# A change to a kernel

A Trainium2 kernel in Tile. Each change is traced through the code before it is run; then its result is given, and at the end why.

## The inputs

From the reference program:

~~~python
D_MODEL = 1024
BATCH = 1
SEQ = 1024
DEPTH = 1
M_HEADS = 4
M_V_DIM = 128
M_QK_DIM = 64
M_CHUNK = 64
A_HEADS = 8
A_HEAD_DIM = 64
WINDOWS = (128, 512, 2048)
DILATIONS = (1, 4, 16)
ROT_DIM = A_HEAD_DIM // 4
ROPE_THETA = 500000.0
MIX_WIDTH = M_HEADS * M_V_DIM + A_HEADS * A_HEAD_DIM
IN_SPLITS = (M_HEADS * M_QK_DIM, M_HEADS * M_QK_DIM, M_HEADS * M_V_DIM, M_HEADS * M_V_DIM,
             4 * M_HEADS, A_HEADS * A_HEAD_DIM, A_HEADS * A_HEAD_DIM, A_HEADS * A_HEAD_DIM)
IN_COLS = sum(IN_SPLITS)
D_FF = 2816
N_MOD = 9
HALF_STEP = 0.5
EPS = 1e-6
NEG_INF = -1e30
DEPTH_2 = 2
HEAD_DIM = 64
ATTN_W = D_MODEL // 2
N_Q_HEADS = ATTN_W // HEAD_DIM
N_KV_HEADS = N_Q_HEADS // 4
GQA_GROUP = N_Q_HEADS // N_KV_HEADS
KV_W = N_KV_HEADS * HEAD_DIM
CONV_W = D_MODEL // 4
CONV_HEADS = CONV_W // HEAD_DIM
CONV_K = 3
FFT_W = D_MODEL // 4
FFT_GROUP_DIM = 64
FFT_GROUPS = FFT_W // FFT_GROUP_DIM
MIX_W = ATTN_W + CONV_W + FFT_W
IN_W = sum(IN_SIZES)
GRID_W = 64
def setup_inputs(seed=0):
    out = dict(first_inputs(seed))
    for name, value in second_inputs(seed + 1).items():
        if name != "x":
            out[name + "_2"] = value
    return out
def setup_inputs(seed=0):
    import zlib
    import numpy as np
    out = dict(_drawn_inputs(seed))
    spreads = {}
    factors = {'g_ffn1': 8.0,
     'g_mix': 7.952,
     'g_q': 8.0,
     'g_k': 8.0,
     'g_mh': 51.436,
     'g_ffn2': 8.0,
     'g_final': 2.763,
     'b_ada_2': 8.0,
     'q_gain_2': 8.0,
     'k_gain_2': 8.0,
     'ln_b_2': 3.898}
    for name, (base, spread) in spreads.items():
        noise = np.random.default_rng([zlib.crc32(name.encode()), seed]).standard_normal(out[name].shape)
        drawn = base * np.exp(spread * noise) if base else spread * noise
        out[name] = __import__('jax').numpy.asarray(drawn.astype(out[name].dtype))
    for name, factor in factors.items():
        out[name] = (out[name] * factor).astype(out[name].dtype)
    return out
~~~

## The kernel

This version passes the check below. Parts that the changes do not touch are left out, as marked.

~~~python
import math
from contextlib import ExitStack
import numpy as np
import concourse.bass as bass
import concourse.tile as tile
from concourse import mybir
from concourse._compat import with_exitstack
F32 = mybir.dt.float32
F32R = mybir.dt.float32r
BF = mybir.dt.bfloat16
AF = mybir.ActivationFunctionType
OP = mybir.AluOpType
AX = mybir.AxisListType
PSUM = bass.MemoryType.PSUM
DRAM = bass.MemoryType.DRAM
P = 128
T = 1024
HT = 512
NK = 8
DFF = 2816
NFF = DFF // P
EPS = 1e-6
LN_EPS = 1e-5
ALPHA = 4 ** 0.25
BIG = 3.0e38
NEG = -1.0e30
LOG1, LOG2 = -3.1948089599609375e-05, 0.693115234375
EXPLOG = "natural_log_exp_and_others"
SILU = "silu_and_others"
HALVES = (slice(0, HT), slice(HT, T))
VEC = {}
def _vec_layout():
    at = 0
    for name, n in (("c", 8), ("b_ada", 72), ("g_ffn1", 8), ("g_mix", 8), ("g_ffn2", 8), ("g_final", 8),
                    ("g_mh", 4), ("g_q", 1), ("g_k", 1), ("gate_bias", 1), ("c_2", 8), ("b_ada_2", 48),
                    ("q_gain_2", 2), ("k_gain_2", 2), ("conv_w_2", 12), ("ln_g_2", 16), ("ln_b_2", 16)):
        VEC[name] = (at, n)
        at += n
    return at
NVEC = _vec_layout()
class Pipe:
    def __init__(self):
        self.live, self.side = [], []
    def step(self):
        self.live = [g for g in self.live if next(g, self) is not self]
    def start(self, g):
        if next(g, self) is not self:
            self.live.append(g)
    def aside(self, items, rate=1.0):
        self.side.append(Stream(items, rate))
    def go(self, g, parts=1):
        self.step()
        self.start(g)
        for i in range(parts):
            if i:
                self.step()
            for f in self.side:
                f.feed(self)
    def beside(self):
        for f in self.side:
            f.feed(self)
    def flush(self):
        side, self.side = self.side, []
        for f in side:
            self.run(f.items())
    def until(self, done):
        idle = 0
        while not done():
            idle = 0 if self.live else idle + 1
            assert idle < 64, "waits for ever"
            self.step()
            for f in self.side:
                f.feed(self)
    def drain(self):
        self.flush()
        while self.live:
            self.step()
    def weave(self, main, *streams, drain=True):
        def feed():
            for f in list(streams) + self.side:
                f.feed(self)
# ... lines 82 to 93 left out
        if drain:
            for f in streams:
                self.run(f.items())
    def run(self, items):
        for g in items:
            if callable(g):
                while not g():
                    assert self.live, "waits for ever"
                    self.step()
            else:
                self.go(g)
class Stream:
    def __init__(self, it, rate):
        self.it, self.rate, self.due, self.held = iter(it), rate, 0.0, None
    def feed(self, pipe):
        self.due = min(self.due + self.rate, 1 + self.rate)
        while self.due >= 1:
            g = self.held or next(self.it, None)
            self.held = None
            if g is None:
                break
            if callable(g):
                if not g():
                    self.held = g
                    break
                continue
            pipe.start(g)
            self.due -= 1
    def items(self):
        if self.held:
            yield self.held
        yield from self.it
class Weights:
    def __init__(self, b, views, dve=False):
        self.b, self.views, self.dve = b, views, dve
        self.load = b.fetch_w
        self.stg, self.w = [], []
    def fetch(self, n):
        while len(self.stg) < min(n, len(self.views)):
            self.stg.append(self.load(*self.views[len(self.stg)]))
    def split(self, n):
        while len(self.w) < min(n, len(self.views)):
            self.fetch(len(self.w) + 1)
            i = len(self.w)
            self.w.append(self.b.split_w(self.stg[i], self.dve))
            self.stg[i] = None
    def begin(self, n=1):
        self.fetch(n + 2)
        self.split(n)
    def get(self, i, ahead=1):
        self.split(i + 1)
        if ahead:
            self.fetch(i + 3 + ahead)
            self.split(i + 1 + ahead)
        return self.w[i]
class Build:
    NU = 43
    NH = 14
    NA = 4
    NE = 6
    R1, R2, R3, R4, R5, R6 = 0.5, 2.6, 0.5, 1.3, 0.4, 1.0
    def __init__(self, ctx, tc, a, taps=None, stop=None):
        self.tc, self.nc, self.a, self.taps, self.stop = tc, tc.nc, a, taps or {}, stop
        self.S = ctx.enter_context(tc.tile_pool(name="sb", bufs=1))
        self.PS = ctx.enter_context(tc.tile_pool(name="pp", bufs=1, space=PSUM))
        self.D = ctx.enter_context(tc.tile_pool(name="dr", bufs=1, space=DRAM))
        self.epoch = None
        self.epoch_ins = []
        self.preload = None
        self.pipe = Pipe()
        self.ready = set()
    def U(self, dt=F32, shape=(P, T), name="u"):
        return self.S.tile(list(shape), dt, name=name, tag="u", bufs=self.NU)
    def pair(self, name="pair"):
        return self.U(F32R, (P, 2, HT), name)
    def half(self, dt=F32, name="hf"):
        return self.S.tile([P, HT], dt, name=name, tag="hf", bufs=self.NH)
    def small(self, shape, dt=F32, name="small", bufs=1):
        return self.S.tile(list(shape), dt, name=name, tag=name, bufs=bufs)
    def ps(self, shape=(P, HT), dt=F32):
        return self.PS.tile(list(shape), dt, name="ps", tag="ps", bufs=8)
    def dram(self, shape, name):
        return self.D.tile(list(shape), F32, name=name, tag=name, bufs=1)
    def use_set(self, name):
        if self.epoch == name:
            return
        ins = self.nc.scalar.preload_act_table_set(name)
        for i in self.epoch_ins:
            self._after(ins.ins, i)
        if self.preload is not None and not self.epoch_ins:
            self._after(ins.ins, self.preload)
        self.epoch, self.preload, self.epoch_ins = name, ins.ins, []
    def _after(self, ins, dep):
        self.tc.add_manual_dep(ins, dep.name, mybir.DependencyInfo(
            mybir.DependencyClass.NoSync, mybir.DependencyReason.DATA), reason="table set")
    def act(self, out, in_, func, **kw):
        self.use_set(SILU if func == AF.Silu else EXPLOG)
        i = self.nc.scalar.activation(out, in_, func, **kw)
        self._after(i.ins, self.preload)
        self.epoch_ins.append(i.ins)
    def copy(self, out, in_, scale=1.0):
        self.nc.scalar.activation(out, in_, AF.Copy, scale=scale)
    def recip(self, out, in_):
        self.act(out, in_, AF.Ln)
        self.act(out, out, AF.Exp, scale=-1.0)
    def sigmoid(self, out, in_):
        self.act(out, in_, AF.Exp, scale=-1.0)
        self.act(out, out, AF.Ln, bias=1.0)
        self.act(out, out, AF.Exp, scale=-1.0)
    def rsqrt(self, out, in_, scale, eps_col):
        self.act(out, in_, AF.Ln, bias=self.eps[:, eps_col:eps_col + 1], scale=scale)
        self.act(out, out, AF.Exp, scale=-0.5)
    def split(self, src, hi, lo, dve=False):
        if dve:
            self.nc.vector.tensor_copy(hi, src)
        else:
            self.copy(hi, src)
        self.nc.vector.tensor_tensor(lo, src, hi.bitcast(F32), OP.subtract)
    def lows(self, lo, e, hi, pool=False):
        eng = self.nc.gpsimd if pool else self.nc.vector
        eng.tensor_tensor(lo, e, hi.bitcast(F32), OP.subtract)
    def load(self, dst, src):
        self.nc.sync.dma_start(dst.bitcast(F32) if dst.dtype == F32R else dst, src)
    def store(self, dst, src):
        self.nc.sync.dma_start(dst, src.bitcast(F32) if src.dtype == F32R else src)
    def fetch_w(self, view, kk, cc):
        s = self.U(F32, (P, kk, cc), "stg")
        self.load(s, view)
        return s
    def fetch_rows(self, w, blocks):
        s = self.U(F32, (P, len(blocks), w.shape[2]), "stg")
        at = 0
        while at < len(blocks):
            n = 1
            while at + n < len(blocks) and blocks[at + n] == blocks[at] + n:
                n += 1
            self.load(s[:, at:at + n], w[:, blocks[at]:blocks[at] + n])
            at += n
        return s
    def split_w(self, s, dve=False):
        hi = self.U(F32R, s.shape, "wh")
        lo = self.U(F32R, s.shape, "wl")
        self.split(s, hi, lo, dve)
        return hi, lo
    def cols(self, w, starts):
        v = w.rearrange("(k p) n -> p k n", p=P)
        return Weights(self, [(v[:, :, c:c + P], v.shape[1], P) for c in starts])
    def gemm(self, ps, w, col, H, h, parts=1, ks=None):
        n = len(H)
        mm = self.nc.tensor.matmul
        for k in ks or range(n):
            wh, wl = (t[:, k, col:col + P] for t in w)
            rh, rl = H[k][h][:, 0], H[k][h][:, 1]
            mm(ps, wh, rh, start=k == 0, stop=False)
            mm(ps, wh, rl, start=False, stop=False)
            mm(ps, wl, rh, start=False, stop=k == n - 1)
            if k < n - 1 and (k + 1) * parts % n == 0:
                yield
    def new_h(self, n=NK):
        return [[None, None] for _ in range(n)]
    def whole(self, H, h):
        return lambda: (id(H), h) in self.ready
    def consts(self):
        nc, a = self.nc, self.a
        self.idr = self.small([P, P], F32R, name="ident")
        self.ident = self.idr.bitcast(F32)
        f = self.half(name="identf")
        nc.sync.dma_start(f[:, :P], a["c_ident"])
        nc.vector.tensor_copy(self.idr, f[:, :P])
        self.vec = self.small([P, NVEC], name="vec")
        nc.sync.dma_start(self.vec, a["vec"])
        self.onesr = self.small([P, P], F32R, name="ones")
        self.ones = self.onesr.bitcast(F32)
        nc.vector.memset(self.ones, 1.0)
        self.bd = self.small([P, P], F32R, name="bd")
        bd = self.bd.bitcast(F32)
        nc.vector.memset(bd, 0.0)
        nc.vector.memset(bd[0:64, 0:64], 1.0)
        nc.vector.memset(bd[64:128, 64:128], 1.0)
        self.eps = self.small([P, 2], name="eps")
        nc.vector.memset(self.eps[:, 0:1], EPS)
        nc.vector.memset(self.eps[:, 1:2], LN_EPS)
        self.zeror = self.small([P, P], F32R, name="zeror")
        nc.vector.memset(self.zeror.bitcast(F32), 0.0)
        self.alt = self.small([P, 2], F32R, name="alt")
        alt = self.small([P, 2], name="altf")
        nc.sync.dma_start(alt, a["c_alt"])
        nc.vector.tensor_copy(self.alt, alt)
        self.mod = self.small([P, 72], name="mod")
        self.mod2 = self.small([P, 48], name="mod2")
        self.coef = self.small([P, 64], name="coef")
    def v(self, name, i=None):
        at, n = VEC[name]
        return self.vec[:, at:at + n] if i is None else self.vec[:, at + i:at + i + 1]
    def load_x(self, h):
        nc = self.nc
        x = self.a["x"].rearrange("o (t p) f -> p (o t) f", p=P)
        if h == 0:
            self.X = [self.U(name="x") for _ in range(NK)]
        xin, r = [self.U(name="xin") for _ in range(4)], self.small([P, 4], name="rx", bufs=2)
        for t in range(4):
            self.load(xin[t], x[:, 4 * h + t, :])
# ... lines 296 to 343 left out
        def load(q):
            t = self.U(F32, (P, 2, 512), "adaw")
            self.load(t, w[c0 // HT][:, 2 * q:2 * q + 2])
            return t
# ... lines 348 to 371 left out
        for _ in range(late):
# ... lines 373 to 376 left out
        for _ in range(late):
# ... lines 378 to 381 left out
    def add_sq(self, acc, x, first):
        if first:
            self.nc.scalar.activation(acc, x, AF.Square)
        else:
            sq = self.half(name="sq")
            self.nc.scalar.activation(sq, x, AF.Square)
            self.nc.vector.tensor_tensor(acc, acc, sq, OP.add)
    def parts(self, x):
        p = [self.half(F32R, name="sp") for _ in range(2)]
        self.split(x, *p)
        return p
    def total2(self, p, ones):
        ps = self.ps()
        for i in range(2):
            self.nc.tensor.matmul(ps, ones, p[i], start=i == 0, stop=i == 1)
        return ps
    def total(self, acc):
        ps = self.ps()
        self.nc.tensor.matmul(ps, self.ones, acc, start=True, stop=True)
        return ps
    def modulate(self, t, s, H, k, h):
        H[k][h] = p = self.pair("H")
        self.nc.scalar.activation(p[:, 0], t, AF.Identity, bias=s)
        self.nc.vector.scalar_tensor_tensor(p[:, 1], t, s, p[:, 0].bitcast(F32), OP.add, OP.subtract)
# ... lines 406 to 446 left out
    SEVEN = (("a11", "b11", "x"), ("a12", "b21", "y"), ("s2", "t2", "x"), ("s1", "t1", "z"), ("s3", "t3", "x"),
             ("s4", "b22", "z"), ("a22", "t4", "x"))
    SUMS = {-1: ("s1", "a21", "a22", OP.add), 0: ("s2", "s1", "a11", OP.subtract),
            2: ("s3", "a11", "a21", OP.subtract), 3: ("s4", "a12", "s2", OP.subtract)}
    LAG = 4
# ... lines 452 to 456 left out
        def fetch(i):
            if i < len(pairs):
                r = [self.fetch_w(*view(pairs[i], o)) for o in range(2)]
                for o in range(2):
                    for q in range(2):
                        Wr[i, f"a{o + 1}{q + 1}"] = r[o].rearrange("p k c -> p (k c)")[:, HALVES[q]]
        def sums(n):
            for d, (name, a, b, op) in self.SUMS.items():
                if (n - d) % 7 == 0 and 0 <= (n - d) // 7 < len(pairs):
                    i = (n - d) // 7
                    Wr[i, name] = t = self.half(name="ws")
                    nc.gpsimd.tensor_tensor(t, Wr[i, a], Wr[i, b], op)
        def prep(n):
            sums(n)
            if 0 <= n < len(seq):
                i, j = seq[n]
                W[n] = p = self.pair("W")
                self.split(Wr[i, self.SEVEN[j][0]], p[:, 0], p[:, 1])
                if j == 2:
                    fetch(i + 2)
# ... lines 477 to 511 left out
    def ffn(self, H, X, XD, wgu, wdown, gate, fill, done, late, squares=True, begin=False):
# ... lines 513 to 515 left out
        G = len(groups)
        act, order, views = {}, {}, []
        AD = self.dram([NFF, 2, 2, P, HT], "act")
        def use(key, *view):
            order[key] = len(views)
            views.append(view)
# ... lines 522 to 527 left out
        def gu(f, h, ahead=2, parts=1):
            pg, pu = self.ps(), self.ps()
            yield from self.gemm(pg, ws.get(order[f, 0], ahead), 0, H, h, parts)
            if parts > 1:
                yield
            yield from self.gemm(pu, ws.get(order[f, 1], ahead), 0, H, h, parts)
            yield
            yield from swiglu(f, h, pg, pu)
        def spill(f, h, e):
            p = self.pair("act")
            self.split(e, p[:, 0], p[:, 1])
            if f in kept:
                act[f, h] = p
            else:
                self.store(AD[f, h].rearrange("s p n -> p s n"), p)
        def swiglu(f, h, pg, pu):
            e = self.half(name="e")
            self.act(e, pg, AF.Silu)
            nc.vector.tensor_tensor(e, e, pu, OP.mult)
            yield
            spill(f, h, e)
        def gu_start(f):
            w, p = [ws.get(order[f, o], 2 if f == o == 0 else 1) for o in range(2)], [self.ps(), self.ps()]
            for ks in range(4), range(4, NK):
                for o in range(2):
                    yield from self.gemm(p[o], w[o], 0, H, 0, 1, ks)
                yield
            yield from swiglu(f, 0, *p)
# ... lines 556 to 570 left out
        def fetch_act(g, h):
            for f in groups[g]:
                if f not in kept:
                    act[f, h] = p = self.pair("act")
                    self.load(p, AD[f, h].rearrange("s p n -> p s n"))
        def out(g, m, h, acc=None):
            A = [[act[f, 0], act[f, 1]] for f in groups[g]]
            ps = self.ps()
            yield from self.gemm(ps, wd.get(4 * g + m // 2), (m % 2) * P, A, h)
            yield
            x = X[m][:, HALVES[h]]
            nc.vector.scalar_tensor_tensor(x, ps, gate[:, m:m + 1], x, OP.mult, OP.add)
            if acc is not None:
                self.add_sq(acc, x, m == 0)
# ... lines 585 to 602 left out
        B = {}
# ... lines 604 to 609 left out
        def ready():
            for h in range(2):
                pipe.go(gu(n - 1, h, 0, 4), 8)
            pipe.until(lambda: (id(H), "combined") in self.ready)
        rest = list(range(n, NFF))
        def beside(i):
            if i % 14 == 8 and i < 105:
                fill()
            if i == 7 * len(rest) - 4:
                wd.fetch(1)
            if i == 7 * len(rest) - 1:
                wd.split(1)
        self.products(rest, lambda f, o: (wgu[o * NFF + f], NK, P), B, post, beside, ready)
        def load_x(k):
            if k < NK:
                X[k] = self.U(name="x")
                self.load(X[k], XD[k * P:(k + 1) * P])
# ... lines 627 to 649 left out
    def spill_heads(self, D, m, h, p):
        for e in range(2):
            self.store(D[2 * m + e].rearrange("(s p) n -> p s n", s=2)[:, :, HALVES[h]], p[64 * e:64 * e + 64])
# ... lines 653 to 678 left out
    def keep_post(self, ps, m, h, D):
        t = self.half(name="keep")
        self.copy(t, ps)
        yield
        self.store(D[m * P:(m + 1) * P, HALVES[h]], t)
    def mixer_proj(self, H):
        nc, a, pipe = self.nc, self.a, self.pipe
        D = self.dr = {}
        for n in ("aq", "ak"):
            D[n] = self.dram([8, P, T], n)
        for n in ("mq", "mk"):
            D[n] = self.dram([4, P, T], n)
        for n in ("mv", "mo", "av"):
            D[n] = self.dram([512, T], n)
        tiles = [("gate", 0, 12)]
        for n, s, c in (("mq", 0, 2), ("mk", 2, 2), ("mv", 4, 4), ("mo", 8, 4)):
            tiles += [(n, m, s + m) for m in range(c)]
        for m in range(4):
            tiles += [(n, m, s + m) for n, s in (("aq", 13), ("ak", 17), ("av", 21))]
        ws = Weights(self, [(a["w_in"][s], NK, P) for _, _, s in tiles])
        ws.begin()
        yield
        z = self.U(name="gz")
        cos, sin = self.U(name="cos"), self.U(name="sin")
        gq = self.small([P, 1], name="gq1")
        shuf = [i ^ 8 for i in range(32)]
        def heads_post(ps, n, m, h):
            sc = 0.125 if n == "mk" else 1.0
            p = self.pair("mqk")
            self.copy(p[:, 0], ps, scale=sc)
            nc.vector.scalar_tensor_tensor(p[:, 1], ps, sc, p[:, 0].bitcast(F32), OP.mult, OP.subtract)
            yield
            self.spill_heads(D[n], m, h, p)
        def item(i, h, ahead=1, parts=1):
# ... lines 713 to 718 left out
            elif n in ("mq", "mk"):
                yield from heads_post(ps, n, m, h)
            elif n in ("mv", "av"):
                yield from self.keep_post(ps, m, h, D[n])
            elif n == "mo":
# ... lines 724 to 746 left out
        def second():
            self.load(cos, a["c_cos1"])
            self.load(sin, a["c_sin1"])
            nc.vector.tensor_scalar(gq, self.v("g_q"), 0.125, None, OP.mult)
            for i in range(9, len(tiles)):
                for h in range(2):
                    yield item(i, h)
        yield first
        yield second
    def gates(self, z):
        nc = self.nc
        yield
        L, F = self.U(name="gL"), self.U(name="gF")
# ... lines 760 to 777 left out
        nc.vector.tensor_tensor(F, F, M, OP.add)
        self.ucol = self.small([P, 8, 8], name="ucol")
        for b in range(2):
            ps = self.ps([P, 4, P])
# ... lines 782 to 788 left out
        D = self.dr
# ... lines 790 to 793 left out
    def mlstm_prep(self, heads):
        nc, D = self.nc, self.dr
        ld = self.load
        self.idd = self.small([P, P], F32R, name="idd")
        for i in range(2):
            r = slice(64 * i, 64 * i + 64)
            for j in range(2):
                nc.vector.tensor_copy(self.idd[r, 64 * j:64 * j + 64], self.ident[r, r])
        def load(hd):
            Q1, Q2, K = (self.U(F32R, name=n) for n in ("mQ1", "mQ2", "mK"))
            nc.gpsimd.memset(Q2[64:128].bitcast(F32), 0.0)
            ld(K, D["mk"][hd])
            ld(Q1[0:64], D["mq"][hd, 0:64])
            ld(Q1[64:128], D["mq"][hd, 0:64])
            ld(Q2[0:64], D["mq"][hd, 64:128])
            vt = self.U(name="mvt")
            self.load(vt, D["mv"][hd * P:(hd + 1) * P])
            VH, VL = self.U(F32R, (P, 8, P), name="mVH"), self.U(F32R, (P, 8, P), name="mVL")
            heads[hd] = Q1, Q2, K, vt, VH, VL
            yield
        def values(hd, b):
            vt, VH, VL = heads[hd][3:]
            ps = self.ps([P, 4, P])
            for j in range(4):
                s = (4 * b + j) * P
                nc.tensor.transpose(ps[:, j], vt[:, s:s + P], self.ident)
            yield
            self.split(ps, VH[:, 4 * b:4 * b + 4], VL[:, 4 * b:4 * b + 4])
            if b:
                self.ready.add(("mlstm", hd))
        for hd in range(4):
# ... lines 825 to 827 left out
    def mlstm(self, YD, heads):
        nc, D = self.nc, self.dr
        mm = nc.tensor.matmul
        tri = self.small([P, 2, P], name="tri")
        self.load(tri, self.a["c_tri"])
        cut, cutn = (self.small([P, 8], name=n) for n in ("mcut", "mcutn"))
        kw = self.small([P, 4, 8], name="mkw")
        def weights():
            for d, c in ((0, HT - 1), (1, HT)):
                r = slice(4 * d, 4 * d + 4)
                self.load(cutn[:, r], D["nM"][r, c:c + 1].rearrange("r c -> c r").to_broadcast([P, 4]))
            for _ in range(4):
                yield
            nc.vector.tensor_scalar(cut, cutn, -1.0, None, OP.mult)
            for d in range(2):
                r = slice(4 * d, 4 * d + 4)
                for j in range(4):
                    nc.vector.tensor_tensor(kw[:, j, r], self.ucol[:, 4 * d + j, r], cutn[:, r], OP.add)
            self.act(kw, kw, AF.Exp)
        def maxima(hd, h, d, st):
            st["nM"], st["gm"] = self.half(name="nM"), self.half(name="gm")
            r = 4 * d + hd
            for t, n in ((st["nM"], "nM"), (st["gm"], "gm")):
                self.load(t, D[n][r:r + 1, HALVES[h]].to_broadcast([P, HT]))
        def add(st, t, cs):
            if "sum" not in st:
                st["sum"] = t
            else:
                nc.gpsimd.tensor_tensor(st["sum"][:, cs], st["sum"][:, cs], t[:, cs], OP.add)
        def state(hd, h, d, st):
            Q1, Q2, K, _, VH, VL = heads[hd]
            r = 4 * d + hd
            pk = self.ps([P, 4, P])
# ... lines 861 to 879 left out
            C = self.half(F32R, name="mC")
# ... lines 881 to 889 left out
            for i in range(2):
                for q in (Q1, Q2):
                    mm(p2[i], C[:, i * P:(i + 1) * P], q[:, HALVES[h]], start=q is Q1, stop=q is Q2)
            yield
            den, st["num"] = self.half(name="mden"), w
# ... lines 895 to 897 left out
        def block(hd, h, d, j, order, st):
            Q1, Q2, K, _, VH, VL = heads[hd]
            nM = st["nM"]
            E = self.half(name="mE")
# ... lines 902 to 904 left out
            sl, tl, cs = slice(j * P, (j + 1) * P), slice(h * HT + c0, h * HT + c1), slice(c0, c1)
            mm(ps[:, cs], K[:, sl], Q1[:, tl], start=True, stop=False)
            mm(ps[:, cs], K[:, sl], Q2[:, tl], start=False, stop=True)
            u = self.ucol[:, j, 4 * d + hd:4 * d + hd + 1]
# ... lines 909 to 968 left out
            p = self.pair("my")
            self.split(x, p[:, 0], p[:, 1])
            self.store(YD[hd, h].rearrange("s p n -> p s n"), p)
            self.ready.add(("y", hd, h))
        groups = [(hd, h, d) for hd in range(4) for h in range(2) for d in range(2)]
        sts = {g: {} for g in groups}
        yield weights()
        maxima(*groups[0], sts[groups[0]])
        for i, g in enumerate(groups):
            hd, h, d = g
            yield lambda: ("mlstm", hd) in self.ready
            st = sts[g]
            st["other"] = sts[hd, h, 0] if d else None
            if h != d:
                yield state(hd, h, d, st)
            order = list(range(4 * h, 4 * h + 4))[::1 - 2 * d]
            for j in order:
                yield block(hd, h, d, j, order, st)
                if j == order[1] and i + 1 < len(groups):
                    maxima(*groups[i + 1], sts[groups[i + 1]])
    def attn1_masks(self):
        nc, a = self.nc, self.a
        m, f = self.U(F32R, name="msk"), self.U(name="mskf")
        self.badd, self.cadd = m[:, 0:384], m[:, 384:768]
        for i, n in enumerate(("c_badd", "c_cadd")):
            self.load(f[:, 384 * i:384 * i + 384], a[n])
        yield
        yield
        yield
        nc.vector.tensor_copy(m[:, 0:768], f[:, 0:768])
    def attn1_consts(self):
        nc = self.nc
        self.K2, self.VN, self.VC = [], [], []
        for i in range(2):
            t = self.U(F32R, name=f"aK2{i}")
            nc.gpsimd.memset(t[64:128].bitcast(F32), 0.0)
            nc.gpsimd.memset(t[64:65].bitcast(F32), -1.0)
            self.K2.append(t)
            for lst in (self.VN, self.VC):
                vh = self.U(F32R, (P, 8, P), name="aVh")
                nc.gpsimd.memset(vh[:, :, 64:128].bitcast(F32), 1.0)
                lst.append(vh)
    WIN = [min(max(P * i - 64, 0), T - 256) for i in range(8)]
    @staticmethod
    def strip(i):
        o = Build.WIN[i] - P * i + P
        return slice(o, o + 256)
    @staticmethod
    def cls(r, c):
        return slice(r + 512 * c, min(T, r + 512 * (c + 1)), 4)
    def attn1_prep(self, heads):
        nc, D = self.nc, self.dr
        mm = nc.tensor.matmul
        ld = self.load
        win, strip, cls = self.WIN, self.strip, self.cls
        def load(hd):
            Q1, K1 = self.U(F32R, name="aQ1"), self.U(F32R, name="aK1")
            ld(Q1, D["aq"][hd])
            ld(K1[0:64], D["ak"][hd, 0:64])
            ld(K1[64:128], D["ak"][hd, 0:64])
            vt = self.U(name="avt")
            self.load(vt[0:64], D["av"][64 * hd:64 * hd + 64])
            scores[hd] = Q1, K1, self.small([P, 16], name="amc", bufs=4), vt
            yield
        def load2(hd):
            Q1, K1, _, vt = scores[hd]
            Q2, K2 = self.U(F32R, name="aQ2"), self.K2[hd % 2]
            ld(Q2[0:64], D["aq"][hd, 0:64])
            ld(K2[0:64], D["ak"][hd, 64:128])
            mt = self.U(F32R, name="amt")
            for t, i in ((Q2, 0), (mt, 8)):
                v = maxd[hd][i:i + 8].rearrange("(o a) b -> o (a b)", o=1)
                self.load(t[64:128], v.to_broadcast([64, T]))
            vl = self.U(F32R, (P, 2, 8, 64), name="aVl")
            heads[hd] = Q1, Q2, K1, K2, self.VN[hd % 2], self.VC[hd % 2], vl, vt
            for _ in range(5):
                yield
            nc.vector.tensor_tensor(Q2[64:128].rearrange("p (i r) -> p i r", r=4),
                                    Q2[64:128].bitcast(F32).rearrange("p (i r) -> p i r", r=4),
                                    mt[64:128].bitcast(F32).rearrange("p (r i) -> p i r", r=4), OP.max)
            self.ready.add(("attn1", hd))
        def values(hd, b):
            vn, vc, vl, vt = heads[hd][4:]
            ps = self.ps([P, 8, 64])
            for j in range(8):
                s = cls(*divmod(j, 2)) if b else slice(j * P, (j + 1) * P)
                nc.tensor.transpose(ps[:, j], vt[0:64, s], self.ident[0:64, 0:64])
            yield
            self.split(ps, (vn, vc)[b][:, :, 0:64], vl[:, b])
            if b:
                self.ready.add(("attn1 v", hd))
        def maxima(hd, q):
            Q1, K1, mc, _ = scores[hd]
            ps = self.ps([P, 2, 256])
            for e in range(2):
                i = 2 * (q % 4) + e
                if q < 4:
                    mm(ps[:, e], Q1[:, i * P:(i + 1) * P], K1[:, win[i]:win[i] + 256], start=True, stop=True)
                else:
                    r, c = divmod(i, 2)
                    mm(ps[:, e], Q1[:, cls(r, c)], K1[:, r::4], start=True, stop=True)
            yield
            for e in range(2):
                i = 2 * (q % 4) + e
                msk = self.badd[:, strip(i)] if q < 4 else self.cadd[:, P - P * (i % 2):384 - P * (i % 2)]
                col = 8 * (q // 4) + i
                nc.vector.tensor_tensor_reduce(ps[:, e], ps[:, e], msk.bitcast(F32), 1.0, -BIG, OP.add, OP.max,
                                               accum_out=mc[:, col:col + 1])
        def rows(hd):
            yield
            ps = self.ps([P, P])
            nc.tensor.transpose(ps[0:16], scores[hd][2], self.ident)
            yield
            r = self.small([16, P], F32R, name="mrow", bufs=2)
            self.copy(r, ps[0:16])
            maxd[hd] = self.dram([16, P], f"max1_{hd}")
            self.store(maxd[hd], r)
        def there(hd):
            return lambda: all((n, hd // 2) in self.ready for n in ("aq", "ak", "av"))
        scores, maxd = {}, {}
        yield there(0)
        yield self.attn1_masks()
        yield load(0)
        yield lambda: hasattr(self, "cadd")
        for hd in range(9):
            if hd < 7:
                if hd > 1:
                    yield lambda: ("attn1 on", hd - 2) in self.ready
                yield there(hd + 1)
                yield load(hd + 1)
            for q in range(8):
                if hd < 8:
                    yield maxima(hd, q)
                if hd > 0:
                    if q == 1:
                        if hd == 1:
                            yield lambda: all(there(i)() for i in range(8))
                            self.attn1_consts()
                        if hd > 2:
                            yield lambda: ("attn1 done", hd - 3) in self.ready
                        yield lambda: hd - 1 in maxd
                        yield load2(hd - 1)
                    elif q > 5:
                        yield values(hd - 1, q - 6)
            if hd < 8:
                yield rows(hd)
    def attn1(self, YD, Y, heads, beside):
        nc = self.nc
        mm = nc.tensor.matmul
        win, strip, cls = self.WIN, self.strip, self.cls
        def exps():
            return self.U(shape=(P, 4, 256), name="aE"), self.U(F32R, (P, 4, 256), name="aEh")
        def classes(hd, c, st):
            Q1, Q2, K1, K2, vn, vc, vl = heads[hd][:7]
            E, Eh = exps()
            for b in range(2):
                ps = self.ps([P, 2, 256])
                for e in range(2):
                    r = 2 * b + e
                    mm(ps[:, e], K1[:, cls(r, c)], Q1[:, r::4], start=True, stop=False)
                    mm(ps[:, e], K2[:, cls(r, c)], Q2[:, r::4], start=False, stop=False)
                    mm(ps[:, e], self.idr, self.cadd[:, P - P * c:384 - P * c], start=False, stop=True)
                self.act(E[:, 2 * b:2 * b + 2], ps, AF.Exp)
            yield
            self.copy(Eh, E)
            yield
            El = self.U(F32R, (P, 4, 256), name="aEl")
            self.lows(El, E, Eh, pool=True)
            yield
            if c == 0:
                st["acc"] = [self.ps([P, 2, 256]) for _ in range(2)]
            acc = st["acc"]
            for r in range(4):
                v = 2 * r + c
                o = acc[r // 2][:, r % 2]
                mm(o, vc[:, v], Eh[:, r], start=c == 0 and r % 2 == 0, stop=False)
                mm(o[0:64], vl[:, 1, v], Eh[:, r], start=False, stop=False)
                mm(o, vc[:, v], El[:, r], start=False, stop=c == 1 and r % 2 == 1)
            if c == 0:
                return
            yield
            st["C"] = self.U(shape=(P, 4, 256), name="aC")
            for b in range(2):
                self.copy(st["C"][:, 2 * b:2 * b + 2], acc[b])
        def band(hd, q, st):
            Q1, Q2, K1, K2, vn, vc, vl = heads[hd][:7]
            E, Eh = exps()
            for b in range(2):
                ps = self.ps([P, 2, 256])
                for e in range(2):
                    i = 4 * q + 2 * b + e
                    ks, qs = slice(i * P, (i + 1) * P), slice(win[i], win[i] + 256)
                    mm(ps[:, e], K1[:, ks], Q1[:, qs], start=True, stop=False)
                    mm(ps[:, e], K2[:, ks], Q2[:, qs], start=False, stop=False)
                    mm(ps[:, e], self.idr, self.badd[:, strip(i)], start=False, stop=True)
                self.act(E[:, 2 * b:2 * b + 2], ps, AF.Exp)
            yield
# ... lines 1166 to 1191 left out
            O, R = self.U(name="aO"), self.U(name="aR")
# ... lines 1193 to 1214 left out
        for hd in range(8):
# ... lines 1216 to 1223 left out
    def w_out_head(self, w, gate, XD, YD):
        ws = Weights(self, [(w[i][:, 0:4], 4, 256) for _ in range(2) for i in range(4)])
        Y = [[None, None] for _ in range(4)]
        def loads(h):
            for k in range(4):
                Y[k][h] = self.pair("ym")
                self.load(Y[k][h], YD[k, h].rearrange("s p n -> p s n"))
            for _ in range(3):
                yield
            self.ready.add(("ym", h))
        def item(m, h):
            ps = self.ps()
            yield from self.gemm(ps, ws.get(4 * h + m // 2), (m % 2) * P, Y, h)
            x = self.half(name="xh")
            xd = XD[m * P:(m + 1) * P, HALVES[h]]
            self.load(x, xd)
            yield
            self.nc.vector.scalar_tensor_tensor(x, ps, gate[:, m:m + 1], x, OP.mult, OP.add)
            yield
            self.store(xd, x)
            self.ready.add(("x", m, h))
        def begin():
            ws.begin()
            yield
        yield lambda: ("y", 2, 1) in self.ready
        yield begin()
        for h in range(2):
            yield lambda: all(("y", hd, h) in self.ready for hd in range(4))
            yield loads(h)
            yield lambda: ("ym", h) in self.ready
            for m in range(NK):
                yield item(m, h)
    def w_out(self, Y, YD, w, gate, X, XD, done, late):
# ... lines 1257 to 1259 left out
        def load(h):
            for k in range(3):
                Y[k][h] = self.pair("y")
                self.load(Y[k][h], YD[4 + k, h].rearrange("s p n -> p s n"))
            yield
        def item(m, h):
            ps = self.ps()
            yield from self.gemm(ps, ws.get(m // 2), (m % 2) * P, Y, h, 1, range(3))
            if h == 0 and m < n:
                yield
            yield from self.gemm(ps, ws.get(m // 2), (m % 2) * P, Y, h, 1, range(3, 4))
            yield
            x = X[m][:, HALVES[h]]
            self.nc.vector.scalar_tensor_tensor(x, ps, gate[:, m:m + 1], x, OP.mult, OP.add)
            self.add_sq(accs[h], x, m == 0)
            self.store(XD[m * P:(m + 1) * P, HALVES[h]], x)
        def early(m):
            next(items[m])
            yield
        n = 4
        items = [item(m, 0) for m in range(n)]
        def beside():
            ws.begin()
            yield lambda: ("attn1 y", 2) in self.ready
            yield load(0)
            for m in range(n):
                yield early(m)
        yield beside()
        pipe.until(lambda: all(("x", m, h) in self.ready for m in range(NK) for h in range(2)))
        for h in range(2):
            if h:
# ... lines 1291 to 1303 left out
    def row(self, src, name):
        t = self.U(name=name)
        self.load(t, src.to_broadcast([P, T]))
        return t
    def moments(self, x):
        nc = self.nc
        b, mv = self.small([P, 2, 6], name="bn", bufs=2), self.small([P, 3], name="mv", bufs=4)
        for i in range(2):
            nc.vector.bn_stats(b[:, i], x[:, HALVES[i]])
        nc.vector.bn_aggr(mv[:, 0:2], b.rearrange("p a b -> p (a b)"))
        return mv
    def standard(self, x, out):
        mv = self.moments(x)
        yield
        self.rsqrt(mv[:, 2:3], mv[:, 1:2], 1.0, 1)
        yield
        self.nc.vector.tensor_scalar(out, x, mv[:, 0:1], mv[:, 2:3], OP.subtract, OP.mult)
# ... lines 1321 to 1338 left out
    def from_ffn(self, X, g, XT, a, s, H, h):
        nc = self.nc
        us = {}
        def item(t):
# ... lines 1343 to 1345 left out
            yield
            x, r = self.U(name="xt"), self.small([P, 3], name="rms", bufs=2)
            ps = [p.rearrange("p a b -> p (a b)") for p in ps]
            for i in range(2):
# ... lines 1350 to 1364 left out
    def layer(self, l, H, XT, late, nxt=None):
        nc, a, pipe = self.nc, self.a, self.pipe
        mm = nc.tensor.matmul
        D = self.dr = {}
        D["q"], D["k"] = self.dram([8, P, T], f"q_{l}"), self.dram([2, P, T], f"k_{l}")
        D["v"], D["ga"] = self.dram([P, T], f"v_{l}"), self.dram([512, T], f"ga_{l}")
        YD = D["y"] = self.dram([4, 2, 2, P, HT], f"y2_{l}")
        tiles = {}
# ... lines 1373 to 1386 left out
        self.load(sin, a["c_sin2"])
        gq = self.small([P, 1], name="gq2", bufs=2)
        nc.vector.tensor_scalar(gq, self.v("q_gain_2", l), 0.125, None, OP.mult)
        shuf = [i ^ 16 for i in range(32)]
        fu = [self.U(name="fu") for _ in range(2)]
        G = [self.U(name="fgate") for _ in range(2)]
        conv = {}
        def silu(ps, out):
            s = self.half(name="sil")
            self.sigmoid(s, ps)
            nc.vector.tensor_tensor(out, s, ps, OP.mult)
# ... lines 1398 to 1458 left out
        Y = self.new_h()
        prep.rate = self.R4
        order = (2, 3, 0, 1)
        wso = Weights(self, [(a["w_out_2"][l, c][:, 2 * q:2 * q + 2], 2, HT) for c in range(2) for q in order], True)
        def branches(h):
            for k in range(4):
                Y[4 + k][h] = self.pair("y")
                self.load(Y[4 + k][h], YD[k, h].rearrange("s p n -> p s n"))
        def ahead(j):
            if j == 0:
                branches(0)
            wso.fetch(j + 3)
            wso.split(j - 1)
# ... lines 1472 to 1477 left out
            def products(c, i):
                wh, wl = wso.get(4 * c + i)
                q = order[i]
                for j in range(2):
                    y, o = Y[2 * q + j][h], ps[c]
                    mm(o, y[:, 0, ts], wh[:, j], start=i == j == 0, stop=False)
                    mm(o, y[:, 0, ts], wl[:, j], start=False, stop=False)
                    mm(o, y[:, 1, ts], wh[:, j], start=False, stop=i == 3 and j == 1)
            def residual(c):
                hs = HALVES[c]
                nc.vector.tensor_tensor(z[:, hs], ps[c], g1[:, hs], OP.mult)
                nc.vector.scalar_tensor_tensor(z[:, hs], x[:, hs], ALPHA, z[:, hs], OP.mult, OP.add)
# ... lines 1490 to 1523 left out
        def features():
            for h in range(2):
                yield lambda: len(us[h]) == 4
                yield from self.to_features([us[h][t] for t in range(4)], nxt[1], nxt[2], nxt[3], h)
        if nxt is not None:
            pipe.aside(features(), 2)
        def beside(i):
            for _ in range(2):
                next(first[i])
                yield
# ... lines 1534 to 1551 left out
    def fourier(self, l, fu, G, YD):
        nc, a = self.nc, self.a
        mm = nc.tensor.matmul
        F, AB, O = {}, {}, {}
# ... lines 1556 to 1620 left out
        def store(i):
            yield
            for h in range(2):
                p = self.pair("fy")
                self.split(G[i][:, HALVES[h]], p[:, 0], p[:, 1])
                self.store(YD[2 + i, h].rearrange("s p n -> p s n"), p)
# ... lines 1627 to 1637 left out
    def attn2_prep(self, l, heads):
# ... lines 1639 to 1641 left out
        KV = {}
        def load_kv(kv):
            K1, K2 = self.U(F32R, name="bK1"), self.U(F32R, name="bK2")
            nc.gpsimd.memset(K2[64:128].bitcast(F32), 0.0)
            nc.gpsimd.memset(K2[64:65].bitcast(F32), -1.0)
            ld(K1[0:64], D["k"][kv, 0:64])
            ld(K1[64:128], D["k"][kv, 0:64])
            ld(K2[0:64], D["k"][kv, 64:128])
            vt = self.U(name="bvt")
            self.load(vt[0:64], D["v"][64 * kv:64 * kv + 64])
            vh, vl = self.U(F32R, (P, 8, P), name="bVh"), self.U(F32R, (P, 8, P), name="bVl")
            nc.gpsimd.memset(vh[:, :, 64:128].bitcast(F32), 1.0)
            nc.gpsimd.memset(vl[:, :, 64:128].bitcast(F32), 0.0)
            KV[kv] = K1, K2, vh, vl
            yield
            ps = self.ps([P, 8, 64])
            for j in range(8):
                nc.tensor.transpose(ps[:, j], vt[0:64, j * P:(j + 1) * P], self.ident[0:64, 0:64])
            yield
            self.split(ps, vh[:, :, 0:64], vl[:, :, 0:64])
        def load(hd):
            Q1 = self.U(F32R, name="bQ1")
            ld(Q1, D["q"][hd])
            scores[hd] = Q1, KV[hd // 4], self.small([P, 24], name="bmc", bufs=3)
            yield
        def maxima(hd, i):
            Q1, (K1, _, _, _), mc = scores[hd]
            pss = [self.ps() for _ in range(2)]
            for h in range(2):
                mm(pss[h], Q1[:, i * P:(i + 1) * P], K1[:, HALVES[h]], start=True, stop=True)
            yield
            for h in range(2):
                nc.vector.tensor_reduce(mc[:, 8 * h + i:8 * h + i + 1], pss[h], AX.X, OP.max)
        def rows(hd):
            mc = scores[hd][2]
            yield
            nc.vector.tensor_tensor(mc[:, 16:24], mc[:, 0:8], mc[:, 8:16], OP.max)
            yield
            ps = self.ps([P, P])
            nc.tensor.transpose(ps[0:8], mc[:, 16:24], self.ident)
            yield
            r = self.small([16, P], F32R, name="mrow", bufs=2)
            self.copy(r[0:8], ps[0:8])
            maxd[hd] = self.dram([8, P], f"max2_{l}_{hd}")
            self.store(maxd[hd], r[0:8])
        def load2(hd):
            Q1, kv, _ = scores[hd]
            Q2 = self.U(F32R, name="bQ2")
            ld(Q2[0:64], D["q"][hd, 0:64])
            ld(Q2[64:128], maxd[hd].rearrange("(o a) b -> o (a b)", o=1).to_broadcast([64, T]))
            heads[hd] = (Q1, Q2) + kv
            yield
            yield
            yield
            self.ready.add((l, "attn2", hd))
        def begin(hd):
            yield lambda: all((l, n, m) in self.ready for n, m in (("k", 0), ("v", 0), ("q", hd // 2)))
            if hd > 2:
                yield lambda: (l, "attn2 on", hd - 3) in self.ready
            if hd % 4 == 0:
                yield load_kv(hd // 4)
            yield load(hd)
        scores, maxd = {}, {}
        yield from begin(0)
        for hd in range(9):
# ... lines 1707 to 1716 left out
    def attn2(self, l, Y, heads, late, beside):
        nc, D = self.nc, self.dr
        mm = nc.tensor.matmul
        def block(hd, j, st):
            Q1, Q2, K1, K2, vh, vl = heads[hd]
            ks = slice(j * P, (j + 1) * P)
            E, Eh = self.U(name="bE"), self.U(F32R, name="bEh")
            for h in range(2):
                ps = self.ps()
                mm(ps, K1[:, ks], Q1[:, HALVES[h]], start=True, stop=False)
                mm(ps, K2[:, ks], Q2[:, HALVES[h]], start=False, stop=True)
                self.act(E[:, HALVES[h]], ps, AF.Exp)
# ... lines 1729 to 1749 left out
            R = self.U(name="bR")
# ... lines 1751 to 1764 left out
        for hd in range(8):
# ... lines 1766 to 1774 left out
    def tap(self, name, tiles):
        if name in self.taps:
            for k, t in enumerate(tiles):
                self.store(self.taps[name][k * P:(k + 1) * P], t)
    def run(self):
        nc, a, pipe = self.nc, self.a, self.pipe
        self.consts()
        cs = self.small([P, 8], name="cs")
        self.sigmoid(cs, self.v("c"))
        nc.vector.tensor_tensor(cs, cs, self.v("c"), OP.mult)
        mod, mod2, coef = self.mod, self.mod2, self.coef
        wa = a["w_ada"]
        def ada1(c0):
            return self.ada(wa, cs, self.v("b_ada"), mod, c0, ahead=c0 < 2048, late=2 * (c0 >= 2048))
        def ada2(l, c0):
            row = (self.g1[l][:, c0 - 2048:c0 - 1536], a["b_ada_2"][l:l + 1, c0:c0 + 512]) if c0 >= 2048 else None
            return self.ada(a["w_ada_2"][l], self.v("c_2"), self.v("b_ada_2")[:, 24 * l:24 * l + 24],
                            mod2[:, 24 * l:24 * l + 24], c0, row, late=2)
        def scale_col(i, sc, g, ks=slice(0, 8)):
            out = coef[:, i:i + 8]
            nc.vector.scalar_tensor_tensor(out[:, ks], mod[:, sc:sc + 8][:, ks], 1.0, self.v(g)[:, ks],
                                           OP.add, OP.mult)
            return out
        self.g1 = [self.dram([1, T], f"g1{l}") for l in range(2)]
        H = self.new_h()
# ... lines 1800 to 1804 left out
        X = self.X
        chunks1 = list(range(2048, 9216, 512))
        chunks2 = [(l, s) for l in range(2) for s in range(0, 3072, 512)]
        def fill1():
            if chunks1:
                pipe.start(ada1(chunks1.pop(0)))
            if len(chunks1) == 10:
                nc.vector.tensor_scalar(coef[:, 8:16], mod[:, 16:24], 0.5, None, OP.mult)
        def fill2():
            if chunks2:
                pipe.start(ada2(*chunks2.pop(0)))
        H2 = self.new_h()
        XD = self.dram([T, T], "xspill")
        def to_mixer(h, acc):
            for k in range(NK):
                self.store(XD[k * P:(k + 1) * P, HALVES[h]], X[k][:, HALVES[h]])
            yield self.norm_mod(X, a2, mod[:, 24:32], H2, h, acc)
# ... lines 1822 to 1839 left out
        for _ in range(2):
# ... lines 1841 to 1852 left out
        for _ in ffn:
# ... lines 1854 to 1858 left out
        YD = self.dram([8, 2, 2, P, HT], "y1")
# ... lines 1860 to 1862 left out
        heads = {}
        prep, rest = self.mlstm_prep(heads), Stream(second(), self.R1)
        for _ in range(3):
            pipe.go(next(prep))
            pipe.go(next(rest.it))
        heads1 = {}
        prep1 = Stream(self.attn1_prep(heads1), self.R5)
        Y, X = self.new_h(4), [None] * NK
        head = self.w_out_head(a["w_out"], mod[:, 40:48], XD, YD)
# ... lines 1872 to 1874 left out
        def to_ffn(h, acc):
            yield self.norm_mod(X, a3, mod[:, 48:56], H3, h, acc)
        XT = [self.dram([T, T], f"xres{l}") for l in range(2)]
        c1 = [self.small([P, 8], name=f"c1{l}") for l in range(2)]
        H4, H5 = self.new_h(), self.new_h()
        def to_layer(h, acc):
            if h == 0:
                self.gf = self.row(a["g_final"], "gfin")
            yield from self.from_ffn(X, self.gf, XT[0], c1[0], mod2[:, 0:8], H4, h)
# ... lines 1884 to 1888 left out
        attn = Stream(self.attn1(YD, Y, heads1, next(out)), 0.5)
        head = Stream(head, self.R3)
        pipe.weave(self.mlstm(YD, heads), Stream(prep, 0.18), rest, prep1, attn, head, drain=False)
        prep1.rate = self.R2
        rest.rate = self.R6
        pipe.weave(attn.items(), rest, prep1, head)
        for _ in out:
# ... lines 1896 to 1903 left out
        for _ in ffn:
# ... lines 1905 to 1908 left out
        for _ in layer0:
# ... lines 1910 to 1913 left out
        for _ in layer1:
# ... lines 1915 to 1917 left out
def tile_kernel(ctx, tc, a, taps=None, stop=None):
    b = Build(ctx, tc, a, taps, stop)
    b.run()
def slabs(w, c):
    k, n = w.shape
    return np.ascontiguousarray(w.reshape(k // P, P, n // c, c).transpose(2, 1, 0, 3))
def tables():
# ... lines 1925 to 1950 left out
    out["c_alt"] = np.tile(np.where(np.arange(P) % 2, -1.0, 1.0).astype(f)[:, None], (1, 2))
# ... lines 1952 to 1959 left out
def layouts(i):
    out = {}
    f = np.float32
    def cols(v):
        v = np.asarray(v).reshape(-1)
        return np.ascontiguousarray(v.reshape(-1, P).T)
# ... lines 1966 to 1968 left out
    two = lambda v: np.tile(np.asarray(v).reshape(-1, 64), (1, 2)).T
# ... lines 1970 to 1996 left out
def kernel(**inputs):
# ... lines 1998 to 2001 left out
    for name, v in layouts(inputs).items():
        arrays[f"in_{name}"] = v
        a[name] = nc.dram_tensor(f"in_{name}", v.shape, mybir.dt.from_np(v.dtype), kind="ExternalInput").ap()
    a["out"] = nc.dram_tensor("out_0", (1, T, T), F32, kind="ExternalOutput").ap()
# ... lines 2006 to 2010 left out
~~~

## The check

Each version is built for the chip and then run in the instruction-level simulator with its race detector on. The run must end, and the outputs must be finite and agree with the reference within bounds. A version can fail by a data race, a semaphore race, a deadlock, NaN or inf, wrong values, a read of memory that it has not written, or a refusal by the build. The simulator fills memory that was never written with NaN and refuses most reads of bytes that still belong to an earlier tile. Tile gives a tile its slot at its first write; tiles of one tag take their slots in the order in which the code first writes them, while other ready work may be reordered; a deadlock over slots is found when the kernel is built.

## Change 1, to the kernel above

~~~diff
--- before.py
+++ after.py
@@ -151,7 +151,7 @@
     NH = 14
     NA = 4
     NE = 6
-    R1, R2, R3, R4, R5, R6 = 0.5, 2.6, 0.5, 1.3, 0.4, 1.0
+    R1, R2, R3, R4, R5, R6 = 0.42, 2.6, 0.5, 1.3, 0.6, 1.0
     def __init__(self, ctx, tc, a, taps=None, stop=None):
         self.tc, self.nc, self.a, self.taps, self.stop = tc, tc.nc, a, taps or {}, stop
         self.S = ctx.enter_context(tc.tile_pool(name="sb", bufs=1))
@@ -1102,7 +1102,7 @@
                 if hd > 0:
                     if q == 1:
                         if hd == 1:
-                            yield lambda: all(there(i)() for i in range(8))
+                            yield lambda: all(there(i)() for i in range(6))
                             self.attn1_consts()
                         if hd > 2:
                             yield lambda: ("attn1 done", hd - 3) in self.ready
~~~

### Trace

1. The diff, hunk by hunk.
   - Hunk 1: `R1` goes from 0.5 to 0.42. It is the feed rate of `rest = Stream(second(), self.R1)`, the remaining input projection. `R5` goes from 0.4 to 0.6, the rate of `prep1`, the `attn1_prep` stream. Both touch only the code order of the streams' work, first writes to tags `u`, `hf`, `ps` and the small tags included.
   - Hunk 2: the gate before `self.attn1_consts()` shrinks from `there(0..7)` to `there(0..5)`. It concerns six `u` tiles: two `aK2` and four `aVh`.

2. Can an attention load read a projection before it is written? `there(hd)` tests `(n, hd // 2)`, so `range(6)` covers tiles m=0,1,2 and leaves m=3. Heads 6 and 7 are loaded by `load(hd + 1)` at hd=5 and hd=6, each behind its own `yield there(hd + 1)`, which tests m=3. `load2` uses heads already loaded. The data question is closed by that line.

3. Do the six constants depend on the projection? `attn1_consts` only runs `nc.gpsimd.memset` on fresh tiles: rows 64:128 of K2, and columns 64:128 of VN and VC. The other parts are written by `load2` and by the split in `values`. No new operand or engine use appears. The removed wait guards capacity: at the old gate every projection item had been issued.

4. Where does the new gate open? The tile list is gate 0, mq 1-2, mk 3-4, mv 5-8, mo 9-12, then aq, ak, av in threes at 13-24. `second` yields 16 tiles times 2 halves = 32 items. Three pulls precede the weave, leaving about 29. Taking one feed per main item (the weave body is left out), old rate 0.5 ends near step 58 and new rate 0.42 near step 69. The main stream has 1 + 4 x 18 = 73 items.

5. First trips of `prep1` at 0.6: m=0 is complete after 14 projection items, 11 of them fed, near step 26. Masks, load(0), load(1), eight maxima and rows make 12 items, ending near step 46. `load(2)` follows, then two maxima, near step 51. The m=2 gate opens after 26 items, 23 of them fed, near step 55. Before the change, 12 items at 0.4 from step 22 end near step 52, and the constants come near step 60, when the projection was over. So the constants move from after the projection to before its last three weight tiles.

6. Live `u` tiles near step 55, against `NU = 43`. H2 holds 8 x 2 = 16 pairs, read by every item up to tile 24. `cos` and `sin` are 2. `Weights.get(22)` leaves w22 and w23 split (4) and staging for 24 (1). The mlstm preparation, 3 items per head at 0.18, has finished head 3 near step 50, so head 3 holds Q1, Q2, K, VH, VL (5) and head 2 is retired. The mask tile is 1. Attention heads 0, 1, 2 hold Q1, K1, vt, which is 9. Sum: 38. The constants add 6: 44.

7. Could some of those retire in time? w22 and w23 can, once their products run. That leaves 40 with the staging tile. Next in code order comes `load2(0)`: Q2, mt, vl, 3 more, reaching 43. `mt` can retire after its max. `w_out_head` starts once `("y", 2, 1)` is ready, at about the same time: `ws.begin()` takes three staging tiles and splits one, leaving 4 slots held. Pairs named `my` and those of the projection's own posts also come from `u`.

8. Does an excess only delay, or form a cycle? Splitting tile 24 first-writes `wh` and `wl` in tag `u`, and in code order this can fall behind the constants, `load2` and the `w_out` weights. H2 retires only after the products of tile 24. Head 3 of mlstm retires only after blocks that need `mS` pairs, also later in the tag's order. Attention Q1, K1 and K2 retire only in `attn1`. So slots asked for earlier wait on H2, and H2 waits on slots asked for later: a cycle, if the count stands.

9. Does the old schedule fit the same count? Near step 55 it holds about 38 without the constants, plus up to 4 for `w_out`, about 42, within 43. Near step 60 the 16 H2 pairs and the projection weights are gone when the six arrive. The count agrees with the passing constant.

10. Other places. PSUM allocation stays at `bufs=8`. `amc` has 4 buffers and its pacing keeps `("attn1 on", hd - 2)`. The printed part of `hf` shows no longer lifetime. The exact feeding in `weave` and the last lines of mlstm_prep are left out, so the margin is uncertain by a few slots.

11. Weighing: no data hazard or illegal operand appears. The one fault met is slot exhaustion, with six long-lived tiles claimed while H2's sixteen are still needed. The forecast is a deadlock over `u` slots found at the build, with doubt from the unseen weave lines.

Verdict before the run: it deadlocks (chance of passing: 36 in 100).

### Result

The version deadlocked.

~~~text
DeadlockException: Deadlock detected!
Tile wl_8800 (needed by I-8802, InstTensorTensor from kernel.py::211) is waiting for a slot of tag 'u' of pool 'sb' (bufs=43); all of that tag's slots are held by H_5512, H_5517, H_5539, H_5544, H_5549, H_5571, H_5576, H_5581, H_5713, H_5718, H_5742, H_5747, H_5752, H_5769, H_5774, H_5779, aK1_7580, aK1_7673, aK1_8423, aK20_8754, aK21_8761, aQ1_7579, aQ1_7672, aQ1_8422, aQ2_8768, aVh_8757, aVh_8759, aVh_8764, aVh_8766, avt_7584, avt_7677, avt_8427, cos_5658, mK_7949, mQ1_7947, mQ2_7948, mVH_7957, mVL_7958, msk_7540, sin_5659, stg_8356, stg_8592, wh_8799.
Tile nM_8987 (needed by I-8989, InstDMACopy from kernel.py::216) is waiting for a slot of tag 'hf' of pool 'sb' (bufs=14); all of that tag's slots are held by gm_7994, gm_8193, gm_8431, gm_8623, gm_8776, mE_8791, mE_8852, mE_8928, mE_8951, mks_8912, nM_8775, q_8846, q_8922, r_8923.
If the tiles on a line above must be live at the same time, raise bufs= for their tag or give some of them another tag.
  line 2006, in kernel: with tile.TileContext(nc) as tc:
~~~

## Trying a fix

Steps 6 to 8 found it: of tag `u`'s 43 slots, 16 are `H`, six are `aK20_8754`, `aK21_8761` and four `aVh`, and `aQ2_8768` follows; `wl_8800` then gets none. `range(6)` set it off; in this fix the constants again wait for all projections.

~~~diff
--- before.py
+++ after.py
@@ -1103,5 +1103,5 @@
                     if q == 1:
                         if hd == 1:
-                            yield lambda: all(there(i)() for i in range(6))
+                            yield lambda: all(there(i)() for i in range(8))
                             self.attn1_consts()
                         if hd > 2:
~~~

Without the six constants and `aQ2_8768`, the listed holders fall from 43 to 36, and `wl_8800` makes 37. `H` can then retire before the constants come. Both new rates stay. The risk is R1 = 0.42: the projection likely now overlaps the `w_out_head` weights and four `ym` pairs, near 43 slots by count. By then the last projection weights are probably split, so a pass is more likely than a second deadlock. Chance of passing: 73 in 100.

The patched version passed the check.

The run confirms that restoring `range(8)` suffices with both new rates kept; the patched version was not run on a chip. The patch cures the fault by taking back the second hunk, and gives up the earlier setup of the constants. The forecast's overlap with `w_out_head` and `ym` guessed at the left-out weave lines; the pass rules out a deadlock there but confirms no count.

## Why change 1 failed

The rule is that long-lived tiles may take slots of a tag only if enough remain for the first writes that other holders must see before they can retire. It comes from the way slots are given: at the first write, and within a tag in code order. In the passing kernel the gate before `attn1_consts` kept this order, as it opened only after every aq, ak and av tile was ready.

On a chip. The build stops while the instructions are being ordered, so no program exists and nothing reaches a chip.

The trace in hindsight. Steps 6 and 8 decided it. Step 7 also counts `vl` among the tiles of `load2(0)`, but its first write is in `values`, and the message holds no `aVl`. Step 7 is false for w23 in "w22 and w23 can, once their products run": the blocked split is likely tile 23's, since two `stg` are held with `wh_8799`, so its products could not run. Likewise step 8's "Splitting tile 24" is likely one tile late. Without constants and `aQ2` the message holds 36, not 38; w22's pair is absent, likely because its products need no new slot of `u` and could run, as step 7 allowed. The `w_out` pressure in step 7 was a guess: two `stg` and one `wh` fit the projection alone. Steps 4 to 6 rested on the left-out weave and mlstm_prep. The patched version shows that with the old gate the new rates pass; `range(6)` with the old rates was not run, so the new rates may have had a share in the fault. Step 10's ease about `hf` was incomplete: it is full too, but the pass with `hf` unchanged shows no separate fault there.

To carry over. When a readiness gate before long-lived tiles is loosened, or stream rates change, check it as a slot guard too: sum the live tiles of that tag at the new opening point, and see whether, once the tag is full, some holder can still retire without a first write that waits for a slot.
